# A change to a kernel

A Trainium2 kernel in raw Bass. Each change is traced through the code before it is run; then its result is given, and at the end why.

## The inputs

From the reference program:

~~~python
D_MODEL = 1024
BATCH = 1
SEQ = 1024
DEPTH = 1
DEC_BATCH = 1
DEC_SEQ = 64
PAST_LEN = 2048
CHUNK = 64
Q_BLOCK = 128
EPS = 1e-6
NEG_INF = -1e30
SSM_WIDTH = D_MODEL // 2
SSM_GROUP = 16
SSM_GROUPS = SSM_WIDTH // SSM_GROUP
SSM_STATE = 64
DT_MIN = 0.001
DT_MAX = 0.1
N_HEADS = 8
HEAD_DIM = 64
ATTN_WIDTH = N_HEADS * HEAD_DIM
IDX_HEADS = 8
IDX_DIM = 32
IDX_WEIGHT_SCALE = (IDX_HEADS * IDX_DIM) ** -0.5
TOPK_MAX = 256
N_GROUPS = 4
EXPERTS_PER_GROUP = 4
N_EXPERTS = N_GROUPS * EXPERTS_PER_GROUP
EXPERT_DIM = 256
TOP_K_IN_GROUP = 2
IN_SPLITS = (SSM_WIDTH, ATTN_WIDTH, HEAD_DIM, HEAD_DIM, IDX_HEADS * IDX_DIM, IDX_DIM, IDX_HEADS, D_MODEL, D_MODEL)
IN_WIDTH = sum(IN_SPLITS)
IN_OFFSETS = tuple(int(o) for o in np.cumsum(IN_SPLITS)[:-1])
kernel_name = 'chunk_causal_s5_dsa_hmoe_step'
~~~

The reference program's inputs, by name, type and shape:

~~~text
x_prompt: float32 [1, 1024, 1024]
x_sample: float32 [1, 64, 1024]
cache_k: float32 [1, 1, 2048, 64]
cache_v: float32 [1, 1, 2048, 64]
cache_kidx: float32 [1, 1, 2048, 32]
state_ssm_re: float32 [1, 1, 32, 64]
state_ssm_im: float32 [1, 1, 32, 64]
c_prompt: float32 [1, 1024]
c_sample: float32 [1, 1024]
w_ada: float32 [1, 1024, 6144]
b_ada: float32 [1, 6144]
w_in: float32 [1, 1024, 3496]
ssm_a_re: float32 [1, 32, 64]
ssm_a_im: float32 [1, 32, 64]
ssm_log_dt: float32 [1, 32]
ssm_b_re: float32 [1, 32, 64, 16]
ssm_b_im: float32 [1, 32, 64, 16]
ssm_c_re: float32 [1, 32, 16, 64]
ssm_c_im: float32 [1, 32, 16, 64]
ssm_d: float32 [1, 512]
w_glu: float32 [1, 512, 2048]
q_gain: float32 [1, 64]
k_gain: float32 [1, 64]
kidx_gain: float32 [1, 32]
w_attn_out: float32 [1, 512, 1024]
w_out: float32 [1, 1024, 1024]
w_route_group: float32 [1, 1024, 4]
b_route_group: float32 [1, 4]
w_route_expert: float32 [1, 1024, 16]
b_route_expert: float32 [1, 16]
w_gate: float32 [1, 16, 1024, 256]
w_up: float32 [1, 16, 1024, 256]
w_down: float32 [1, 16, 256, 1024]
~~~

## The kernel

This version passes the check below. Parts that the changes do not touch are left out, as marked.

~~~python
import math
from contextlib import ExitStack
import concourse.bass as bass
from concourse import mybir
F32 = mybir.dt.float32
BF16 = mybir.dt.bfloat16
I32 = mybir.dt.int32
U32 = mybir.dt.uint32
ALU = mybir.AluOpType
ACT = mybir.ActivationFunctionType
AX = mybir.AxisListType
P = 128
D = 1024
KD = D // P
SEQ, DEC = 1024, 64
NT = SEQ + DEC
PT = SEQ // P
TILES = PT + 1
PAST = 2048
CB = PAST // P
NS = PAST + DEC
EPS = 1e-6
NEG = -1e30
H, HD = 8, 64
# ... lines 25 to 28 left out
T = 8
NCH = SEQ // T
SCH = DEC // T
COLS = NCH + 1 + SCH + 1
S0 = NCH + 1
NG, EPG, NE, FD = 4, 4, 16, 256
# ... lines 35 to 41 left out
def rows_of(t):
    return P if t < PT else DEC
# ... lines 44 to 52 left out
def constants(nc, m, A):
    made = m.sem("constants_made")
    with nc.Block() as block:
        @block.gpsimd
        def _(pool):
            step = Chain(pool, made)
            step(nc.gpsimd.memset(m.ident[:, :], 0.0))
            step(nc.gpsimd.affine_select(out=m.ident[:, :], in_=m.ident[:, :], compare_op=ALU.not_equal,
# ... lines 61 to 65 left out
def adaln(nc, m, A, first, last, tag):
    with ExitStack() as ctx:
# ... lines 68 to 78 left out
        ps = m.sem("ada_psum_ready" + tag)
        free = m.sem("ada_psum_free" + tag)
        wsrc = A.w_ada.rearrange("(k p) n -> p k n", p=P)
        with nc.Block() as block:
# ... lines 83 to 96 left out
            def _(pe):
                pe.wait_ge(c_in, 48)
                nc.tensor.transpose(m.ps[:, 7, 0:2 * KD], c16[:, :], m.ident[0:2 * KD, 0:2 * KD]).then_inc(c_t, 1)
# ... lines 100 to 120 left out
def mod_columns(nc, m):
    tr = m.sem("modcol_transposed")
    with nc.Block() as block:
        @block.tensor
        def _(pe):
            for j in range(2 * KD):
                i = nc.tensor.transpose(m.ps[:, 0, 2 * j:2 * j + 2], m.modrow[0:2, j * P:(j + 1) * P], m.ident[0:2, 0:2])
# ... lines 128 to 134 left out
def norm_in(nc, m, A):
    with ExitStack() as ctx:
# ... lines 137 to 144 left out
        with nc.Block() as block:
            @block.sync
            def _(sp):
                for t in range(TILES):
# ... lines 149 to 151 left out
                    src = A.x_prompt[0, t * P:(t + 1) * P, :] if t < PT else A.x_sample[0, :, :]
                    sp.dma_start(x[0:r, t % NB, :], src).then_inc(x_in[t % NB], 16)
# ... lines 154 to 189 left out
            def _(pe):
                for t in range(TILES):
# ... lines 192 to 195 left out
                    for k in range(KD):
                        i = nc.tensor.transpose(m.ps[:, 2 * (t % 2) + k // 4, (k % 4) * P:(k % 4) * P + r],
                                                xn[0:r, t % 2, k * P:(k + 1) * P], m.ident[0:r, 0:r])
# ... lines 199 to 202 left out
def project(nc, m, A, O):
    with ExitStack() as ctx:
        sb = lambda name, shape: ctx.enter_context(nc.sbuf_tensor(name, shape, F32))
# ... lines 206 to 224 left out
        with nc.Block() as block:
# ... lines 226 to 252 left out
            def _(pe):
                def transposes(t):
# ... lines 255 to 258 left out
                    for j in range(8):
                        src = (qn[0:r, t % 2, j * P:(j + 1) * P] if j < 4 else
                               m.tokqi[0:r, t % 2, (j - 4) * P:(j - 3) * P] if j < 6 else
                               (kk, ki4)[j - 6][0:r, t % 2, :, :].rearrange("p a d -> p (a d)"))
                        i = nc.tensor.transpose(m.ps[:, 6 + j // 4, (j % 4) * P:(j % 4) * P + r], src, m.ident[0:r, 0:r])
                    i.then_inc(tr, 1)
                pe.wait_ge(gl, 48)
                nc.tensor.transpose(m.ps[0:HD, 7, 0:2], gqr[:, :], m.ident[0:2, 0:2]).then_inc(gqt, 1)
# ... lines 267 to 289 left out
            def _(act):
# ... lines 291 to 293 left out
                for t in range(TILES):
# ... lines 295 to 312 left out
                    src = m.ps[0:r, 4 + t % 2, :]
                    if t < T:
                        i = nc.scalar.copy(m.u[:, :, t, :], src.rearrange("c (g j) -> c g j", j=J))
                    else:
                        i = nc.scalar.copy(m.us[:, :], src)
                    i.then_inc(ue, 1)
            @block.vector
            def _(dve):
# ... lines 321 to 333 left out
                for t in range(TILES):
# ... lines 335 to 357 left out
                    vd = m.v[:, t, :] if t < PT else m.vs[0:DEC, CB, :]
# ... lines 359 to 362 left out
def cache_keys(nc, m, A):
    with ExitStack() as ctx:
        sb = lambda name, shape: ctx.enter_context(nc.sbuf_tensor(name, shape, F32))
# ... lines 366 to 370 left out
        with nc.Block() as block:
# ... lines 372 to 377 left out
            def _(dve):
                dve.wait_ge(ld, 48)
                nc.vector.tensor_copy(m.kTs[:, PAST:], m.kT[:, SEQ:NT])
                nc.vector.tensor_copy(m.kiTs[:, PAST:], m.kiT[:, SEQ:NT])
# ... lines 382 to 388 left out
            def _(pe):
                pe.wait_ge(dup, 1)
                for g in range(2 * CB // 4):
                    if g >= 4:
                        pe.wait_ge(ev, g - 3)
                    for j in range(4):
                        b = (g % 4) * 4 + j
                        src = (kk, ki4)[g // 4][:, b, :, :].rearrange("p a d -> p (a d)")
                        i = nc.tensor.transpose(m.ps[:, g % 4, j * P:(j + 1) * P], src, m.ident[:, :])
# ... lines 398 to 417 left out
def ssm_parameters(nc, m, A):
# ... lines 419 to 421 left out
    with ExitStack() as ctx:
        sb = lambda name, shape: ctx.enter_context(nc.sbuf_tensor(name, shape, F32))
# ... lines 424 to 450 left out
        with nc.Block() as block:
# ... lines 452 to 480 left out
            def _(pe):
                pe.wait_ge(ldp, 1)
                for j in range(5):
                    nc.tensor.transpose(m.ps[:, 0, PAIR * j:PAIR * (j + 1)], rows[:, j, :], m.ident[0:PAIR, 0:PAIR])
                pe.wait_ge(lc, 16 * (3 + 2 * PAIR))
                for j in range(4):
                    i = nc.tensor.transpose(m.ps[:, 1, P * j:P * (j + 1)], cin[:, j // 2, j % 2, :], m.ident[:, :])
# ... lines 488 to 498 left out
                for x in range(8):
                    for y in range(4):
                        n = 4 * x + y
                        i = nc.tensor.transpose(m.ps[:, x, P * y:P * (y + 1)],
                                                wt[:, n // PAIR, n % PAIR, :, :].rearrange("p t j -> p (t j)"), m.ident[:, :])
# ... lines 504 to 516 left out
            def _(act):
                act.wait_ge(trd, 1)
                nc.scalar.activation(dt, ldtT, ACT.Exp).then_inc(a1, 1)
                act.wait_ge(a3, 1)
                nc.scalar.activation(dec, adt, ACT.Exp)
                nc.scalar.activation(m.r8[:, :], adt, ACT.Exp, scale=float(T)).then_inc(a2, 1)
# ... lines 523 to 536 left out
            def _(dve):
# ... lines 538 to 623 left out
                i = v.tensor_tensor(dd[:, :, :], dd[:, :, :], bc(m.ident[0:J, 0:J], 1, G), ALU.mult)
# ... lines 625 to 631 left out
def ssm_scan(nc, m, A, O):
    GQ, PQ = G // 4, PAIR // 4
    with ExitStack() as ctx:
        sb = lambda name, shape: ctx.enter_context(nc.sbuf_tensor(name, shape, F32))
# ... lines 636 to 650 left out
        with nc.Block() as block:
# ... lines 652 to 667 left out
            def _(pe):
                pe.wait_ge(zero, 1)
                for q in range(4):
# ... lines 671 to 674 left out
                    for g in range(GQ):
                        src = m.u[:, GQ * q + g, :, :].rearrange("c t j -> c (t j)")
                        nc.tensor.transpose(m.ps[:, g // 4, (g % 4) * P:(g % 4 + 1) * P], src, m.ident[:, :])
                    for g in range(GQ):
                        i = nc.tensor.transpose(m.ps[:, 2, g * SCH:(g + 1) * SCH], us[:, q % 2, g, :, :].rearrange("c t j -> c (t j)"),
                                                m.ident[0:SCH, 0:SCH])
# ... lines 681 to 703 left out
                    for t in range(T):
                        nc.tensor.transpose(m.ps[:, 4 + t // 4, (t % 4) * P:(t % 4 + 1) * P], y[q][:, t, :], m.ident[:, :])
                    for t in range(T):
                        i = nc.tensor.transpose(m.ps[:, 6, t * SCH:(t + 1) * SCH], ys[q][:, t, :], m.ident[0:SCH, 0:SCH])
                    i.then_inc(ypt, 1)
                pe.wait_ge(fin, 1)
                for j in range(4):
                    i = nc.tensor.transpose(m.ps[0:PAIR, 7, j * P:(j + 1) * P], last[:, j, :], m.ident[:, :])
                i.then_inc(fp, 1)
            @block.scalar
            def _(act):
                for q in range(4):
                    act.wait_ge(yp, q + 1)
                    for x in range(2):
                        src = lambda b, r: m.ps[0:r, b + x, :].rearrange("c (g t i) -> c t g i", g=4, t=T)
                        dst = lambda o: o.rearrange("c t (g i) -> c t g i", i=J)[:, :, x:GQ:2, :]
                        nc.scalar.activation(dst(y[q]), src(0, P), ACT.Gelu_apprx_tanh)
                        i = nc.scalar.activation(dst(ys[q]), src(2, SCH), ACT.Gelu_apprx_tanh)
# ... lines 722 to 776 left out
SC_W = SC_SAMPLE + PAST + DEC
MK_COL = {t: P * sum(j + 1 for j in range(t)) for t in range(PT)}
MK_SAMPLE = P * sum(j + 1 for j in range(PT))
MK_W = MK_SAMPLE + PAST + DEC
def keys_of(t):
    return (P * (t + 1), MK_COL[t]) if t < PT else (PAST + DEC, MK_SAMPLE)
def pieces(n, size=1024):
    return [(k, min(size, n - k)) for k in range(0, n, size)]
def index_scores(nc, m):
    units = [(t, k, w) for t in SEL for k, w in pieces(P * (t + 1))] + [(PT, k, w) for k, w in pieces(PAST + DEC)]
    with ExitStack() as ctx:
        relu = ctx.enter_context(nc.sbuf_tensor("ix_relu", [P, 4, 1024], F32))
        ps, free, rl, acc, chain = (m.sem("ix_" + n) for n in ("psum", "psum_free", "relu", "added", "dve_chain"))
        with nc.Block() as block:
            @block.tensor
            def _(pe):
                n = 0
                for t, k0, w in units:
                    r = rows_of(t)
                    src = m.kiT if t < PT else m.kiTs
                    for h in range(IH):
# ... lines 798 to 800 left out
                        for c, (k, x) in enumerate(pieces(w, 512)):
                            i = nc.tensor.matmul(m.ps[0:r, 2 * (h % 4) + c, 0:x], m.qiT[q, h // 4, t * P:t * P + r],
                                                 src[q, k0 + k:k0 + k + x], start=True, stop=True)
# ... lines 804 to 806 left out
            def _(act):
                n = 0
                for t, k0, w in units:
                    r = rows_of(t)
                    for h in range(IH):
# ... lines 812 to 814 left out
                        src = m.ps[0:r, 2 * (h % 4):2 * (h % 4) + 2, :].rearrange("p b n -> p (b n)")
                        nc.scalar.activation(relu[0:r, n % 4, 0:w], src[:, 0:w], ACT.Relu).then_inc(rl, 1)
                        n += 1
            @block.vector
            def _(dve):
                step = Chain(dve, chain)
                n = 0
                for t, k0, w in units:
                    r = rows_of(t)
                    c = (SC_COL[t] if t < PT else SC_SAMPLE) + k0
# ... lines 825 to 835 left out
                    if t < PT:
                        nc.vector.memset(m.sc[0:DEC, c + w - DEC:c + w], NEG)
SPANS = ((0, 512), (512, 512), (1024, DEC))
def select_keys_and_gates(nc, m, A):
# ... lines 840 to 846 left out
    lists = [(P, SC_COL[t], P * (t + 1), MK_COL[t]) for t in SEL] + [(DEC, SC_SAMPLE, PAST + DEC, MK_SAMPLE)]
    with ExitStack() as ctx:
        sb = lambda name, shape, dt=F32: ctx.enter_context(nc.sbuf_tensor(name, shape, dt))
# ... lines 850 to 856 left out
        hits = sb("tk_hits", [P, PAST + DEC], BF16)
        eq = sb("tk_eq", [P, PAST + DEC])
        pre = sb("tk_pre", [P, PAST + DEC])
# ... lines 860 to 867 left out
        ps, ev, pc = m.sem("gt_psum"), m.sem("gt_from_psum"), m.sem("gt_pool_chain")
        with nc.Block() as block:
            @block.sync
            def _(sp):
                def load(c):
                    for _, at, n, src, off, _ in parts:
                        sp.dma_start(w[:, c % NB, at:at + n, :], src[:, :, off + c * P:off + (c + 1) * P]).then_inc(wl[c % NB], 16)
# ... lines 875 to 885 left out
                sp.dma_start(m.mask[DEC:P, MK_SAMPLE:MK_W], m.mask[0:DEC, MK_SAMPLE:MK_W]).then_inc(dup, 16)
# ... lines 887 to 900 left out
                                                 start=k == 0, stop=k == nk - 1)
                        i.then_inc(ps, 1)
            @block.scalar
            def _(act):
                for u, (c, lo, n) in enumerate(units):
                    if u % 3 == 0 and c >= 2:
                        act.wait_ge(st[c % 2], 32 * (c // 2))
                    if u >= 2:
                        act.wait_ge(pc, 2 * (u - 1))
                    for j, dst in ((GB, gb[:, c % 2, lo:lo + n]), (GA, sga[:, u % 2, 0:n]), (GG, sgg[:, u % 2, 0:n])):
                        act.wait_ge(ps, 4 * u + j + 1)
                        nc.scalar.activation(dst, m.ps[:, (4 * u + j) % 8, 0:n], ACT.Sigmoid).then_inc(ev, 1)
                    act.wait_ge(ps, 4 * u + GV + 1)
                    nc.scalar.copy(gv[:, u % 2, 0:n], m.ps[:, (4 * u + GV) % 8, 0:n]).then_inc(ev, 1)
            @block.gpsimd
            def _(pool):
                step = Chain(pool, pc)
                for u, (c, lo, n) in enumerate(units):
                    pool.wait_ge(ev, 4 * u + 4)
                    if u % 3 == 0 and c >= 2:
                        pool.wait_ge(st[c % 2], 32 * (c // 2))
                    step(nc.gpsimd.tensor_tensor(gv[:, u % 2, 0:n], gv[:, u % 2, 0:n], sgg[:, u % 2, 0:n], ALU.mult))
                    step(nc.gpsimd.tensor_tensor(left[:, c % 2, lo:lo + n], gv[:, u % 2, 0:n], sga[:, u % 2, 0:n], ALU.mult))
            @block.vector
            def _(dve):
                step = Chain(dve, chain)
                v = nc.vector
                def count(j, scalar):
                    r, c, w, _ = lists[j]
                    return v.tensor_scalar(hits[0:r, 0:w], m.sc[0:r, c:c + w], scalar, 0.0, ALU.is_ge, ALU.add,
                                           accum_out=cnt[0:r, j:j + 1])
                step(v.memset(cnt[:, :], 0.0))
                for j in range(NL):
                    step(count(j, 0.0))
                step(v.tensor_scalar(neg[:, :], cnt[:, :], TOPK - 0.5, None, ALU.is_lt))
                step(v.tensor_copy(negi[:, :], neg[:, :]))
                step(v.tensor_scalar(thr[:, :], negi[:, :], 31, None, ALU.logical_shift_left))
                step(v.memset(bit[:, :], 1 << 30))
                STEPS = NL + 4
                with dve.Fori(0, 31) as i:
                    at = STEPS * i
                    v.tensor_tensor(cand[:, :], thr[:, :], bit[:, :].broadcast_to([P, NL]), ALU.bitwise_or).then_inc(loop, 1)
                    dve.wait_ge(loop, at + 1)
                    for j in range(NL):
                        r = lists[j][0]
                        count(j, cand[0:r, j:j + 1].bitcast(F32)).then_inc(loop, 1)
                        dve.wait_ge(loop, at + 2 + j)
                    v.scalar_tensor_tensor(take[:, :], cnt[:, :], TOPK - 0.5, neg[:, :], ALU.is_ge, ALU.not_equal).then_inc(loop, 1)
                    dve.wait_ge(loop, at + STEPS - 2)
                    v.tensor_scalar(bit[:, :], bit[:, :], 1, None, ALU.logical_shift_right).then_inc(loop, 1)
                    v.copy_predicated(thr[:, :], take[:, :], cand[:, :]).then_inc(loop, 1)
                    dve.wait_ge(loop, at + STEPS)
                step(v.tensor_tensor(thr[:, :], thr[:, :], negi[:, :], ALU.add))
                for j, (r, c, w, mc) in enumerate(lists):
                    sc, mk, tf = m.sc[0:r, c:c + w], m.mask[0:r, mc:mc + w], thr[0:r, j:j + 1].bitcast(F32)
                    e, p, need = eq[0:r, 0:w], pre[0:r, 0:w], cnt[0:r, j:j + 1]
                    step(v.tensor_scalar(mk, sc, tf, 0.0, ALU.is_gt, ALU.add, accum_out=need))
                    step(v.tensor_scalar(need, need, -1.0, float(TOPK), ALU.mult, ALU.add))
                    step(v.tensor_scalar(e, sc, tf, None, ALU.is_equal))
                    step(v.tensor_tensor_scan(p, m.ones[0:r, 0:1].broadcast_to([r, w]), e, 0.0, ALU.mult, ALU.add))
                    step(v.scalar_tensor_tensor(e, p, need, e, ALU.is_le, ALU.mult))
                    step(v.scalar_tensor_tensor(mk, e, -1.0, mk, ALU.add, ALU.add))
                    step(v.tensor_scalar(mk, mk, -NEG, None, ALU.mult))
                step(v.memset(m.mask[:, 0:3 * P], 0.0))
                for t in range(2):
                    c = MK_COL[t] + P * (t + 1)
                    i = v.memset(m.mask[0:DEC, c - DEC:c], NEG)
                    if t:
                        i.then_inc(done, 1)
                    else:
                        step(i)
def attention(nc, m):
    units = [(t, h) for t in range(PT) for h in range(H)] + [(PT, h) for h in range(H // 2)]
    NU = len(units)
    chunks = [pieces(keys_of(t)[0]) for t, _ in units]
    blocks = [pieces(keys_of(t)[0], P) for t, _ in units]
    groups = [[b[i:i + 4] for i in range(0, len(b), 4)] for b in blocks]
    c_at = [sum(map(len, chunks[:u])) for u in range(NU + 1)]
    g_at = [sum(map(len, groups[:u])) for u in range(NU + 1)]
    SCALE = HD ** -0.5
# ... lines 981 to 987 stand in the diff
        sm = sb("at_sum", [P, NU])
        rs = sb("at_rsum", [P, NU])
        o = sb("at_o", [P, 2, 512])
        os_ = sb("at_os", [P, 4, HD])
        qz, sp_, sd, mxr, nbr, er, tp, te, pv, oc, rr, otp, ote, osr, osm = (m.sem("at_" + n) for n in (
            "qb_ready", "s_psum", "s_masked", "max_ready", "bias_ready", "exp_ready", "p_transposed", "p_copied",
            "pv_psum", "o_copied", "recip_ready", "o_transposed", "oT_copied", "os_ready", "os_moved"))
        with nc.Block() as block:
            @block.tensor
            def _(pe):
                def scores(u):
                    t, h = units[u]
                    r = rows_of(t)
                    for c, (k0, w) in enumerate(chunks[u]):
                        n = c_at[u] + c
                        if n >= 2:
                            pe.wait_ge(sd, n - 1)
                        for b, (k, x) in enumerate(pieces(w, 512)):
                            out = m.ps[:, 2 * (n % 2) + b, 0:x]
                            if t < PT:
                                half = slice(HD * (h % 2), HD * (h % 2 + 1))
                                i = nc.tensor.matmul(out, m.qT[half, h // 2, t * P:(t + 1) * P],
                                                     m.kT[half, k0 + k:k0 + k + x], start=True, stop=True)
                            else:
                                i = nc.tensor.matmul(out, qb[:, h, :], m.kTs[:, k0 + k:k0 + k + x], start=True, stop=True)
                        i.then_inc(sp_, 1)
                def transposes(u):
                    pe.wait_ge(er, u + 1)
                    for g, bs in enumerate(groups[u]):
                        n = g_at[u] + g
# ... lines 1018 to 1024 stand in the diff
                    pe.wait_ge(te, g_at[u + 1])
                    if h == 0 and t:
                        pe.wait_ge(oc, t)
                    src = m.v if t < PT else m.vs
                    for b, (k, x) in enumerate(blocks[u]):
                        i = nc.tensor.matmul(m.ps[:, 6, h * HD:(h + 1) * HD], pT[0:x, u % 2, b, :], src[0:x, b, :],
                                             start=b == 0, stop=b == len(blocks[u]) - 1)
                    i.then_inc(pv, 1)
                def output(t):
                    pe.wait_ge(oc, t + 1)
                    r = rows_of(t)
                    if t == PT:
                        pe.wait_ge(osm, 32)
                    if t:
                        pe.wait_ge(ote, t)
                    for j in range(4):
                        i = nc.tensor.transpose(m.ps[:, 7, j * P:j * P + r], o[0:r, t % 2, j * P:(j + 1) * P], m.ident[0:r, 0:r])
# ... lines 1042 to 1050 stand in the diff
                        values(u - 1)
                        t, h = units[u - 1]
                        if h == 1 and t:
                            output(t - 1)
                output(PT)
            @block.vector
            def _(dve):
                v = nc.vector
                def normalise(t):
                    first = t * H
                    n = H if t < PT else H // 2
                    dve.wait_ge(pv, first + n)
                    v.reciprocal(rs[:, first:first + n], sm[:, first:first + n]).then_inc(rr, 1)
                    dve.wait_ge(rr, t + 1)
                    if t >= 2:
                        dve.wait_ge(otp, t - 1)
                    dst = o[:, t % 2, :].rearrange("p (h d) -> p h d", d=HD) if t < PT else os_[:, :, :]
                    v.tensor_tensor(dst, m.ps[:, 6, 0:n * HD].rearrange("p (h d) -> p h d", d=HD),
                                    bc(rs[:, first:first + n], 2, HD), ALU.mult).then_inc(oc, 1)
                def place(t):
                    dve.wait_ge(otp, t + 1)
                    r = rows_of(t)
                    v.tensor_copy(m.attnT[:, :, t * P:t * P + r],
                                  m.ps[:, 7, :].rearrange("p (j t) -> p j t", t=P)[:, :, 0:r]).then_inc(ote, 1)
                v.memset(qb[:, :, :], 0.0).then_inc(qz, 1)
                dve.wait_ge(qz, 1)
                for x in range(2):
                    half = slice(HD * x, HD * (x + 1))
                    v.tensor_copy(qb[half, :, DEC * x:DEC * (x + 1)], m.qT[half, :, SEQ:NT]).then_inc(qz, 1)
# ... lines 1080 to 1092 stand in the diff
                    v.tensor_reduce(mx[:, u % 4, 3:4], mx[:, u % 4, 0:len(chunks[u])], AX.X, ALU.max).then_inc(mxr, 1)
                    dve.wait_ge(mxr, u + 1)
                    v.tensor_scalar(nb[:, u:u + 1], mx[:, u % 4, 3:4], -SCALE, None, ALU.mult).then_inc(nbr, 1)
                    if h == 1 and t:
                        normalise(t - 1)
                    if h == 3 and t:
                        place(t - 1)
                normalise(PT)
                place(PT)
            @block.scalar
            def _(act):
                def copies(u):
                    for g, bs in enumerate(groups[u]):
                        n = g_at[u] + g
                        act.wait_ge(tp, n + 1)
                        if u >= 2 and g == 0:
                            act.wait_ge(pv, u - 1)
                        x = bs[-1][1]
                        if x == P:
                            i = nc.scalar.copy(pT[:, u % 2, 4 * g:4 * g + len(bs), :].rearrange("p b n -> p (b n)"),
                                               m.ps[:, 4 + n % 2, 0:len(bs) * P])
                        else:
                            i = nc.scalar.copy(pT[0:x, u % 2, 4 * g, :], m.ps[0:x, 4 + n % 2, 0:P])
                        i.then_inc(te, 1)
# ... lines 1117 to 1123 stand in the diff
                copies(NU - 1)
            @block.sync
            def _(sp):
                sp.wait_ge(oc, TILES)
                dst = o[0:DEC, PT % 2, :].rearrange("p (j x d) -> p j x d", j=4, x=2)
                for x in range(2):
                    sp.dma_start(dst[:, :, x, :], os_[DEC * x:DEC * (x + 1), :, :]).then_inc(osm, 16)
                sp.wait_ge(osm, 32)
def load_q(nc, m):
    ld = m.sem("q_reloaded")
    with nc.Block() as block:
        @block.sync
        def _(sp):
            sp.dma_start(m.qT[:, :, :], m.q_dram).then_inc(ld, 16)
            sp.wait_ge(ld, 16)
def merge(nc, m, A):
    NB = 3
    units = [(c, lo, n) for c in range(KD) for lo, n in SPANS]
    with ExitStack() as ctx:
        sb = lambda name, shape: ctx.enter_context(nc.sbuf_tensor(name, shape, F32))
        w = sb("mg_w", [P, 4, D])
        gb = sb("mg_gb", [P, NB, NT])
        tt = sb("mg_t", [P, 2, 512])
        wl, gl = m.sem("mg_w_loaded"), [m.sem(f"mg_gate_loaded{i}") for i in range(NB)]
        ps, dv = m.sem("mg_psum"), m.sem("mg_dve_chain")
        with nc.Block() as block:
            @block.sync
            def _(sp):
                sp.dma_start(w[:, :, :], A.w_attn_out.rearrange("(k p) n -> p k n", p=P)).then_inc(wl, 16)
                for c in range(KD):
                    if c >= NB:
                        sp.wait_ge(dv, 6 * (c - NB + 1))
                    sp.dma_start(gb[:, c % NB, :], m.gb_dram[:, c, :]).then_inc(gl[c % NB], 16)
                    sp.dma_start(m.mergedT[:, c, :], m.left_dram[:, c, :]).then_inc(gl[c % NB], 16)
            @block.tensor
            def _(pe):
                pe.wait_ge(wl, 16)
                for u, (c, lo, n) in enumerate(units):
                    if u >= 8:
                        pe.wait_ge(dv, 2 * (u - 8) + 1)
                    for k in range(4):
                        i = nc.tensor.matmul(m.ps[:, u % 8, 0:n], w[:, k, c * P:(c + 1) * P], m.attnT[:, k, lo:lo + n],
                                             start=k == 0, stop=k == 3)
                    i.then_inc(ps, 1)
            @block.vector
            def _(dve):
                step = Chain(dve, dv)
                v = nc.vector
                for u, (c, lo, n) in enumerate(units):
                    t, out = tt[:, u % 2, 0:n], m.mergedT[:, c, lo:lo + n]
                    if u % 3 == 0:
                        dve.wait_ge(gl[c % NB], 32 * (c // NB + 1))
                    dve.wait_ge(ps, u + 1)
                    step(v.tensor_tensor(t, m.ps[:, u % 8, 0:n], gb[:, c % NB, lo:lo + n], ALU.mult))
                    step(v.tensor_tensor(out, t, out, ALU.add))
def load_mod_rows(nc, m, dst, first, name):
    ld = m.sem(name)
    with nc.Block() as block:
        @block.sync
        def _(sp):
            for i, j in enumerate(first):
                for s in range(2):
                    sp.dma_start(dst[:, i, s, :], m.mod_dram[s:s + 1, j * D:(j + 1) * D].broadcast_to([P, D])).then_inc(ld, 16)
            sp.wait_ge(ld, 32 * len(first))
def output_projection(nc, m, A):
    with ExitStack() as ctx:
        sb = lambda name, shape: ctx.enter_context(nc.sbuf_tensor(name, shape, F32))
        x = sb("op_x", [P, 2, D])
        xa = sb("op_xa", [P, 2, D])
        h2 = sb("op_h2", [P, 2, D])
        sq = sb("op_sq", [P, D])
        h2T = sb("op_h2T", [P, 2, KD, P])
        wr = sb("op_wr", [P, KD, NG + NE])
        st = sb("op_st", [P, TILES, 4])
        wl, xl = m.sem("op_w_loaded"), [m.sem(f"op_x_loaded{i}") for i in range(2)]
        x1s, h2s = ([m.sem(f"op_{n}_stored{i}") for i in range(2)] for n in ("x1", "h2"))
        pm, dm, pa, sqr, msr, rtr, rcp, hm, hr, tp, te, rp, re, one = (m.sem("op_" + n) for n in (
            "psum", "gated", "x1_ready", "squared", "mean", "root", "recip", "h2_scaled", "h2_ready",
            "transposed", "h2T_ready", "router_psum", "logits", "scale_ready"))
        g1 = m.modA[:, 0, :, :]
        sc2 = m.modA[:, 1, :, :]
        sh2 = m.modB[:, 0, :, :]
        with nc.Block() as block:
            @block.sync
            def _(sp):
# ... lines 1209 to 1213 left out
                for t in range(TILES + 1):
                    if t < TILES:
# ... lines 1216 to 1218 left out
                        src = A.x_prompt[0, t * P:(t + 1) * P, :] if t < PT else A.x_sample[0, :, :]
                        sp.dma_start(x[0:r, t % 2, :], src).then_inc(xl[t % 2], 16)
# ... lines 1221 to 1231 left out
            def _(pe):
# ... lines 1233 to 1241 left out
                def transposes(t):
# ... lines 1243 to 1246 left out
                    for k in range(KD):
                        i = nc.tensor.transpose(m.ps[:, 4 + k // 4, (k % 4) * P:(k % 4) * P + r],
                                                h2[0:r, t % 2, k * P:(k + 1) * P], m.ident[0:r, 0:r])
                    i.then_inc(tp, 1)
# ... lines 1251 to 1278 left out
            def _(act):
                for t in range(TILES):
# ... lines 1281 to 1287 left out
                    act.wait_ge(tp, t + 1)
# ... lines 1289 to 1293 left out
            def _(dve):
# ... lines 1295 to 1312 left out
                for t in range(TILES):
# ... lines 1314 to 1321 left out
                    if t >= 2:
                        dve.wait_ge(tp, t - 1)
# ... lines 1324 to 1329 left out
def routing(nc, m, A):
    LT = MAXT + 3
    with ExitStack() as ctx:
        sb = lambda name, shape, dt=F32: ctx.enter_context(nc.sbuf_tensor(name, shape, dt))
        bias = sb("rt_bias", [P, NG + NE])
# ... lines 1335 to 1355 left out
        with nc.Block() as block:
            @block.sync
            def _(sp):
                sp.dma_start(bias[:, 0:NG], A.b_route_group.broadcast_to([P, NG])).then_inc(bl, 16)
                sp.dma_start(bias[:, NG:], A.b_route_expert.broadcast_to([P, NE])).then_inc(bl, 16)
# ... lines 1361 to 1379 left out
            def _(act):
                act.wait_ge(ex1, 1)
                nc.scalar.activation(e1, gl, ACT.Exp).then_inc(ea, 1)
                act.wait_ge(ex2, 1)
                nc.scalar.activation(aa, dd, ACT.Exp).then_inc(ea, 1)
            @block.tensor
            def _(pe):
# ... lines 1387 to 1391 left out
                nc.tensor.transpose(m.ps[:, 2, 0:MAXT * 2], rowsf[:, :], m.ident[0:MAXT * 2, 0:MAXT * 2]).then_inc(rp, 1)
            @block.vector
            def _(dve):
# ... lines 1395 to 1406 left out
                step(tt(lg[:, :, :], lg[:, :, :], bc(bias[:, :], 1, TILES), ALU.add))
# ... lines 1408 to 1423 left out
                for c, oh in enumerate((oh1, oh2)):
                    step(tt(s16[:, c], bc(ohg, 3, EPG), bc(oh, 2, NG), ALU.mult))
                    step(v.memset(s16[DEC:P, c, PT, :, :], 0.0))
# ... lines 1427 to 1469 left out
def experts(nc, m, A):
    with ExitStack() as ctx:
        sb = lambda name, shape, dt=F32: ctx.enter_context(nc.sbuf_tensor(name, shape, dt))
# ... lines 1473 to 1483 left out
        ic, rc, tp, xed, xea, gp, slr, hr, dn, yea, yed = (m.sem("ex_" + n) for n in (
# ... lines 1485 to 1494 left out
        def run(engine, body, before=None, after=None):
# ... lines 1496 to 1503 left out
        with nc.Block() as block:
            @block.sync
            def _(sp):
                def weights(i, b):
                    e = sp.value_load(m.tile_expert[0:1, bass.ds(2 * i + b, 1)], min_val=0, max_val=NE - 1)
                    for dst, src in ((wg, A.w_gate), (wu, A.w_up), (wd, A.w_down)):
                        sp.dma_start(dst[:, b, :, :], src[bass.ds(e, 1), :, :].rearrange("o (k p) n -> p (o k) n", p=P)) \
# ... lines 1511 to 1517 left out
            def _(pool):
                def gather(i, b):
                    n = 2 * i + b
                    wait(pool, tp, 4 * n - 4)
# ... lines 1522 to 1550 left out
            def _(pe):
                def transposes(i, b):
                    n = 2 * i + b
                    pe.wait_ge(gl[b], 32 * i + 32)
                    for q in range(4):
                        wait(pe, (xed, xea)[q % 2], 2 * n + q // 2)
                        for k in range(2):
                            for a in range(2):
                                j = nc.tensor.transpose(m.ps[:, q % 2, SLOTS * k + P * a:SLOTS * k + P * (a + 1)],
                                                        xg[:, b, a, P * (2 * q + k):P * (2 * q + k + 1)], m.ident[:, :])
                        j.then_inc(tp, 1)
# ... lines 1562 to 1593 left out
            def _(act):
                def xts(i, b):
                    for q in (1, 3):
                        act.wait_ge(tp, 4 * (2 * i + b) + q + 1)
# ... lines 1598 to 1612 left out
            def _(dve):
                v = nc.vector
                def xts(i, b):
                    for q in (0, 2):
                        dve.wait_ge(tp, 4 * (2 * i + b) + q + 1)
# ... lines 1618 to 1633 left out
        sb = lambda name, shape: ctx.enter_context(nc.sbuf_tensor(name, shape, F32))
# ... lines 1635 to 1680 left out
def program(nc, A, O, stop=99):
# ... lines 1682 to 1684 left out
    m.sem = lambda name: new_semaphore(nc, m, name)
    with ctx:
        def sb(name, shape, dt=F32):
            return ctx.enter_context(nc.sbuf_tensor(name, shape, dt))
        m.ps = ctx.enter_context(nc.psum_tensor("ps", [P, 8, 512], F32))
        m.ident = sb("ident", [P, P])
# ... lines 1691 to 1718 left out
        m.us_dram = nc.dram_tensor("us_dram", [DEC, 512], F32, kind="Internal").ap()
        with nc.sbuf_tensor("u", [P, G, T, J], F32) as m.u, nc.sbuf_tensor("us", [DEC, 512], F32) as m.us:
# ... lines 1721 to 1737 left out
        with ExitStack() as at:
            asb = lambda name, shape, dt=F32: at.enter_context(nc.sbuf_tensor(name, shape, dt))
            m.mask = asb("mask", [P, MK_W], BF16)
            m.kTs = asb("kTs", [P, PAST + DEC])
            with nc.sbuf_tensor("sc", [P, SC_W], F32) as m.sc:
                with nc.sbuf_tensor("kiTs", [P, PAST + DEC], F32) as m.kiTs:
# ... lines 1744 to 1780 left out
_OUTS = [('y_prompt', (1, SEQ, D)), ('y_sample', (1, DEC, D)),
         ('k_prompt', (1, 1, SEQ, HD)), ('v_prompt', (1, 1, SEQ, HD)), ('kidx_prompt', (1, 1, SEQ, ID)),
         ('ssm_re_prompt', (1, 1, G, ST)), ('ssm_im_prompt', (1, 1, G, ST)),
         ('k_sample', (1, 1, DEC, HD)), ('v_sample', (1, 1, DEC, HD)), ('kidx_sample', (1, 1, DEC, ID)),
# ... lines 1785 to 1804 left out
~~~

## The check

Each version is built for the chip and then run in the instruction-level simulator with its race detector on. The run must end, and the outputs must be finite and agree with the reference within bounds. A version can fail by a data race, a semaphore race, a deadlock, NaN or inf, wrong values, a read of memory that it has not written, or a refusal by the build. The simulator fills memory that was never written with NaN and refuses most reads of bytes that still belong to an earlier tile.

## Change 1, to the kernel above

~~~diff
--- before.py
+++ after.py
@@ -981,7 +981,7 @@
     with ExitStack() as ctx:
         sb = lambda name, shape, dt=F32: ctx.enter_context(nc.sbuf_tensor(name, shape, dt))
         qb = sb("at_qb", [P, 4, P])
-        s = sb("at_s", [P, 2, PAST + DEC])
+        s = sb("at_s", [P, 3, PAST + DEC])
         pT = sb("at_pT", [P, 2, CB + 1, P])
         mx = sb("at_mx", [P, 4, 4])
         nb = sb("at_nb", [P, NU])
@@ -1018,7 +1018,7 @@
                         if n >= 2:
                             pe.wait_ge(te, n - 1)
                         for j, (k, x) in enumerate(bs):
-                            i = nc.tensor.transpose(m.ps[0:x, 4 + n % 2, j * P:(j + 1) * P], s[:, u % 2, k:k + x], m.ident[:, :])
+                            i = nc.tensor.transpose(m.ps[0:x, 4 + n % 2, j * P:(j + 1) * P], s[:, u % 3, k:k + x], m.ident[:, :])
                         i.then_inc(tp, 1)
                 def values(u):
                     t, h = units[u]
@@ -1042,9 +1042,10 @@
                     i.then_inc(otp, 1)
                 pe.wait_ge(qz, 4)
                 scores(0)
+                scores(1)
                 for u in range(NU + 1):
-                    if u + 1 < NU:
-                        scores(u + 1)
+                    if u + 2 < NU:
+                        scores(u + 2)
                     if u < NU:
                         transposes(u)
                     if u:
@@ -1080,13 +1081,13 @@
                 v.memset(sm[:, :], 0.0).then_inc(qz, 1)
                 for u, (t, h) in enumerate(units):
                     mc = keys_of(t)[1]
-                    if u >= 2:
-                        dve.wait_ge(tp, g_at[u - 1])
+                    if u >= 3:
+                        dve.wait_ge(tp, g_at[u - 2])
                     for c, (k0, w) in enumerate(chunks[u]):
                         n = c_at[u] + c
                         dve.wait_ge(sp_, n + 1)
                         src = m.ps[:, 2 * (n % 2):2 * (n % 2) + 2, :].rearrange("p b n -> p (b n)")[:, 0:w]
-                        v.tensor_tensor_reduce(out=s[:, u % 2, k0:k0 + w], in0=src, in1=m.mask[:, mc + k0:mc + k0 + w],
+                        v.tensor_tensor_reduce(out=s[:, u % 3, k0:k0 + w], in0=src, in1=m.mask[:, mc + k0:mc + k0 + w],
                                                scale=1.0, scalar=-3.0e38, op0=ALU.add, op1=ALU.max,
                                                accum_out=mx[:, u % 4, c:c + 1]).then_inc(sd, 1)
                     dve.wait_ge(sd, c_at[u + 1])
@@ -1117,7 +1118,7 @@
                 for u, (t, h) in enumerate(units):
                     n = keys_of(t)[0]
                     act.wait_ge(nbr, u + 1)
-                    nc.scalar.activation(s[:, u % 2, 0:n], s[:, u % 2, 0:n], ACT.Exp, bias=nb[:, u:u + 1], scale=SCALE,
+                    nc.scalar.activation(s[:, u % 3, 0:n], s[:, u % 3, 0:n], ACT.Exp, bias=nb[:, u:u + 1], scale=SCALE,
                                          accum_out=sm[:, u:u + 1]).then_inc(er, 1)
                     if u:
                         copies(u - 1)
~~~

### Trace

1. The hunks in order.
- Hunk 1: `s` grows from [P, 2, 2112] to [P, 3, 2112] fp32.
- Hunk 2: the PE transposes read `s[:, u % 3, ...]` and still write banks 4, 5; semaphores `er`, `te`, `tp`.
- Hunk 3: PE issues `scores(0)`, `scores(1)` first, then `scores(u + 2)` in the loop; banks 0 to 3, semaphores `sd`, `sp_`.
- Hunk 4: the DVE wait becomes `tp >= g_at[u - 2]` for u >= 3, and the write goes to `s[:, u % 3]`.
- Hunk 5: the Exp on ACT works in place on `s[:, u % 3]`.

2. Numbers. NU = 64 + 4 = 68. Prompt units have one chunk each (at most 1024 keys), so c_at[u] = u for u <= 64. Sample units have three chunks (1024, 1024, 64). Groups per unit: 1 for t = 0..3, 2 for t = 4..7, 5 for the sample (17 blocks).

3. Can DVE overwrite a slot of `s` still being read? Unit u shares its slot with u - 3. The value g_at[u - 2] counts the groups of units 0..u - 3. At u = 3 the wait is `tp >= g_at[1]` = 1, which is the transposes of unit 0. At u = 35 it is g_at[33] = 34: units 0..31 give 32 and unit 32 gives 2. At u = 67 it is g_at[65] = 96 + 5 = 101, the end of unit 64, and 64 % 3 = 67 % 3 = 1. The increment sits on the last transpose of each group. The Trainium skill, page "PSUM — Partial Sum Buffer", states that matmuls start and complete in program order. The Exp of u - 3 precedes those transposes through `pe.wait_ge(er, u + 1)`. The slot is free when written.

4. All three users index with `u % 3`, and ACT and PE read columns 0:n written by the chunks of the same unit. ACT waits for `nbr >= u + 1`, which follows `dve.wait_ge(sd, c_at[u + 1])`. No unwritten byte is read.

5. Banks 0 to 3. `scores` keeps `pe.wait_ge(sd, n - 1)` for n >= 2, so chunk n - 2 has been read before its bank pair is rewritten. `scores(0)` uses n = 0, banks 0/1, and `scores(1)` uses n = 1, banks 2/3; neither needs a wait. Both are prompt units, issued after `qz >= 4`.

6. Does the earlier issue of scores make a cycle in ordinary prompt trips? PE trip u runs scores(u + 2), transposes(u), values(u - 1). scores(u + 2) has n = u + 2 and needs `sd >= u + 1`, the DVE chunk of unit u. DVE unit u needs `tp >= g_at[u - 2]` (trip u - 3) and scores(u) (trip u - 2), both earlier. Trip 0: scores(2) needs sd >= 1, and DVE unit 0 needs only sp_ >= 1. This is met.

7. The `normalise` calls on DVE. After unit u with h == 1 and t >= 1, `normalise(t - 1)` waits `pv >= 8(t - 1) + 8 = 8t`. That is values(8t - 1), issued at the end of PE trip 8t. DVE stands after unit 8t + 1. For t = 1: trip 8 begins with scores(10), needing sd >= 9, which is DVE unit 8, done before unit 9. transposes(8) needs er >= 9, so ACT needs nbr >= 9 and copies(6) before it; both are available. values(7) needs `te >= g_at[8]`, copies(7), which follows Exp(8). pv reaches 8. Trip 9: scores(11) needs sd >= 10 (unit 9, done). values(8) has h == 0 and waits `oc >= 1`, which normalise(0) gives. For prompt tiles this closes.

8. `place(t - 1)` after unit 8t + 3 waits `otp >= t`. output(t - 1) is issued in trip 8t + 2, after values(8t + 1). That trip begins with scores(8t + 4), needing `sd >= 8t + 3`, DVE unit 8t + 2, which precedes the wait. For single-chunk units this is met.

9. The sample tile, with three chunks per unit. c_at[64] = 64, c_at[65] = 67, c_at[66] = 70, c_at[67] = 73, c_at[68] = 76.
- Trip 62: scores(64), n = 64, 65, 66, needs sd >= 63, 64, 65. sd >= 65 is DVE chunk 64, the first of unit 64. DVE unit 64 waits `tp >= g_at[62]`, transposes up to unit 61, issued in trip 61. No normalise or place lies after units 60 to 63. Met.
- Trip 63: scores(65), n = 67, 68, 69, needs sd >= 66, 67, 68. sd >= 68 is chunk 67, the first of unit 65. DVE unit 65 waits `tp >= g_at[63]`, transposes(62), trip 62. Met.
- Trip 64: scores(66), n = 70, 71, 72, needs sd >= 69, 70, 71. The first two are chunks 68 and 69 of unit 65. sd >= 71 is chunk 70, the first of unit 66.

10. Can DVE reach chunk 70? Unit 65 is (t = 8, h = 1). After its `nbr` increment, `if h == 1 and t: normalise(t - 1)` runs normalise(7), with first = 56, n = 8: `dve.wait_ge(pv, 64)`. `pv` rises once per `values` call, so 64 requires values(63). values(63) is issued in trip 64 under `if u: values(u - 1)`, after `scores(u + 2)` = scores(66) and transposes(64). PE stands inside scores(66) at `pe.wait_ge(sd, 71)`, with sd = 70 after unit 65. DVE stands at `pv >= 64` with pv = 63, since values(62) in trip 63 was the last. Only DVE raises `sd` and only PE raises `pv`. Each waits on the other.

11. Why does the old order escape? There scores(66) was issued in trip 65, after values(63) in trip 64. Trip 64 held scores(65), needing only sd >= 68, which DVE gives before normalise(7). The new lookahead moves the wait for chunk 70 in front of values(63). All deciding lines are printed.

12. Could a fault come first? `mx[:, u % 4]` is written and read on DVE alone with unchanged waits. `pT` keeps two slots with `act.wait_ge(pv, u - 1)`, and the transposes keep `pe.wait_ge(te, n - 1)`. Each semaphore that compute instructions raise has a single incrementing engine, so no wait on one of these can be met by mixed increments.

13. Space. The growth is 2112 × 4 = 8448 bytes per partition. The local tiles come to about 2048 + 25344 + 17408 + 64 + 816 + 4096 + 1024, near 50 KiB. `mask` is 6720 × 2 = 13440 bytes and `kTs` is 8448. The long-lived allocations are left out, so the total cannot be formed. The printed nesting suggests `sc` is scoped separately, but its extent is left out too.

14. Weighing. The slot rotation and bank guards hold on the printed lines. A refusal for space remains possible and cannot be shown. The cycle of step 10 is certain on every schedule: PE halts at `sd >= 71` and DVE halts at `pv >= 64`. The forecast is a deadlock in the sample tile of `attention`.

Verdict before the run: it deadlocks (chance of passing: 2 in 100).

### Result

The version deadlocked.

~~~text
DeadlockException: Deadlock detected!
simulate(): machine quiescent with 10 timeline(s) still parked — deadlock:
  Core 0: PE waits for DVE, DVE waits for PE.
  The program has branches, so an instruction said to be still to come may never run.
  Core 0: PE is stuck at I-5868 (Matmult, kernel.py:1012): at_s_masked (Sem123) is 70 and must be >= 71. DVE I-9558 (ISA, kernel.py:1090) would add 1, but comes 5 instructions after I-6586, where DVE is stuck; 5 more instructions would add to it.
  Core 0: DVE is stuck at I-6586 (Reciprocal, kernel.py:1064): at_pv_psum (Sem129) is 63 and must be >= 64. PE I-5900 (Matmult, kernel.py:1030) would add 1, but comes 26 instructions after I-5868, where PE is stuck; 4 more instructions would add to it.
  Core 0: ACT is stuck at I-7010 (EventSemaphore, just before kernel.py:1113): at_p_transposed (Sem127) is 96 and must be >= 97. PE I-5874 (Matmult, kernel.py:1021) would add 1, but comes 5 instructions after I-5868, where PE is stuck; 19 more instructions would add to it.
  Core 0: SP is stuck at I-7060 (DMACopy, kernel.py:1131): at_o_copied (Sem130) is 7 and must be >= 9. DVE I-6589 (TensorTensor, kernel.py:1069) would add 1, but comes 2 instructions after I-6586, where DVE is stuck; 1 more instruction would add to it.
  Core 0: PL is stuck at I-7076 (EventSemaphore): barrier_Pool_Activation_PE_DVE_SP_gather (Sem96) is 0 and must be >= 4. SP I-7073 (Drain, just before kernel.py:1153) would add 1, but comes 3 instructions aft
~~~

## Trying a fix

Step 10 found this cycle: PE's stop at `at_s_masked` 70 of 71 is scores(66), DVE's stop at `at_pv_psum` 63 of 64 is `normalise(7)`. The repair must let DVE finish unit 66 before awaiting values(63), so `normalise` moves to h == 2 and the lookahead stays.

~~~diff
--- before.py
+++ after.py
@@ -1095,5 +1095,5 @@
                     dve.wait_ge(mxr, u + 1)
                     v.tensor_scalar(nb[:, u:u + 1], mx[:, u % 4, 3:4], -SCALE, None, ALU.mult).then_inc(nbr, 1)
-                    if h == 1 and t:
+                    if h == 2 and t:
                         normalise(t - 1)
                     if h == 3 and t:
~~~

DVE supplies chunks 70 to 72 before `normalise(7)`, so trip 64 reaches values(63). Trip 65 needs chunk 73 only after that, and its values(64) gets `oc >= 8`. For prompt tiles, values(8t) now awaits unit 8t + 2, whose scores belong to trip 8t; `place` still follows at h == 3. The ACT copies need only biases set before these waits. No space is added; a later hidden fault is the remaining risk. Chance of passing: 93 in 100.

The patched version passed the check.

The run confirms the cure and the three-slot `s`; the patched version was not run on a chip. It gives up the earlier `normalise`: `values(8t)` now awaits DVE's unit 8t + 2. "The repair must let DVE finish unit 66" is too strong: chunk 70 suffices, and issuing `values(63)` ahead of `scores(66)` on PE also breaks the cycle. "ACT copies need only biases" is false: `copies` also waits on `tp` and `pv`.

## Why change 1 failed

Each engine meets its waits in program order, as the printed loops show, so a wait may not stand ahead of work that its own release depends on through another engine.

A chip would hang too (not run): the Trainium skill, page "Debugging Trainium Hangs", names unsatisfiable semaphore waits as a cause of hangs.

The trace in hindsight. Step 10 decided it, on the chunk counts of step 9, and both hold. Step 13 left the space open because allocations are left out. The result settles that doubt: the failing version was built and simulated, and the patched version keeps the three-slot `s`. Step 8 closed `place` for single-chunk units only. `place(7)` closes as well, since `output(7)` comes in trip 66, which issues no scores. The trace named no second fault, and the patched version's run showed none.

To carry over. When a producer's lookahead is deepened in raw Bass, list for each trip what the earlier call waits for, and check whether the consumer must first pass a wait on work that the producer now issues only after that call. Run this on every trip, and with most care where the units have several chunks, because the wait then reaches into a later unit; here the first such trip, 62, was sound and trip 64 was not.
